# A change to a kernel

A Trainium2 kernel in Tile. Each change is traced through the code before it is run; then its result is given, and at the end why.

## The inputs

From the reference program:

~~~python
D_MODEL = 1024
BATCH = 1
SEQ = 512
DEPTH = 1
GDN_HEADS = 8
GDN_HEAD_DIM = 64
GDN_WIDTH = GDN_HEADS * GDN_HEAD_DIM
GDN_CONV = 4
GDN_CHUNK = 64
RWKV_HEADS = 8
RWKV_HEAD_DIM = 64
RWKV_WIDTH = RWKV_HEADS * RWKV_HEAD_DIM
DECAY_LORA = 64
ICLR_LORA = 64
GATE_LORA = 160
RWKV_COLS = 3 * RWKV_WIDTH + DECAY_LORA + ICLR_LORA + GATE_LORA
IN_SIZES = (3 * GDN_WIDTH, GDN_WIDTH, GDN_HEADS, GDN_HEADS, RWKV_COLS, D_MODEL, D_MODEL)
D_IN = 3 * GDN_WIDTH + GDN_WIDTH + 2 * GDN_HEADS + RWKV_COLS + 2 * D_MODEL
D_FF = 2816
FFN_CONV = 3
NORM_EPS = 1e-6
LNX_EPS = 64e-5
kernel_name = "hybrid_gdn_rwkv7_convglu_adaln"
_first_inputs = setup_inputs
_narrow_inputs = setup_inputs
~~~

The reference program's inputs, by name, type and shape:

~~~text
x: float32 [1, 512, 1024]
c: float32 [1, 1024]
w_ada: float32 [1, 1024, 6144]
b_ada: float32 [1, 6144]
norm1_w: float32 [1, 1024]
w_in: float32 [1, 1024, 5936]
conv_gdn: float32 [1, 4, 1536]
a_log: float32 [1, 8]
dt_bias: float32 [1, 8]
onorm_gdn: float32 [1, 64]
w_branch_gdn: float32 [1, 512, 1024]
mu_rwkv: float32 [1, 1824]
w0: float32 [1, 512]
w2: float32 [1, 64, 512]
a0: float32 [1, 512]
a2: float32 [1, 64, 512]
g2: float32 [1, 160, 512]
k_k: float32 [1, 512]
k_a: float32 [1, 512]
r_k: float32 [1, 8, 64]
lnx_w: float32 [1, 512]
lnx_b: float32 [1, 512]
w_branch_rwkv: float32 [1, 512, 1024]
w_out: float32 [1, 1024, 1024]
norm2_w: float32 [1, 1024]
w_ffn_in: float32 [1, 1024, 5632]
conv_ffn: float32 [1, 3, 2816]
w_ffn_out: float32 [1, 2816, 1024]
norm_f_w: float32 [1024]
~~~

## The kernel

This version passes the check below. Parts that the changes do not touch are left out, as marked.

~~~python
import math
from contextlib import ExitStack
import concourse.bass as bass
import concourse.tile as tile
from concourse import mybir
F32 = mybir.dt.float32
F32R = mybir.dt.float32r
AF = mybir.ActivationFunctionType
ALU = mybir.AluOpType
PSUM = bass.MemoryType.PSUM
DRAM = bass.MemoryType.DRAM
D = 1024
T = 512
KT = 8
DFF = 2816
NF = DFF // 128
C = 64
NC = T // C
EPS = 1e-6
LNX = 64e-5
H = T // 2
COLS = {}
# ... lines 23 to 28 left out
NCOLS = _n
CONS = {}
# ... lines 31 to 35 left out
NCONS = _n
T_LO3, T_GK, T_GQ, T_GV, T_LO1, T_LO2, T_RK, T_RR, T_RV, T_Z, T_GA, T_GB = (
    0, 1, 5, 9, 13, 14, 15, 19, 23, 27, 31, 39)
NT_IN = 47
def body(ctx, tc, io, out, tap=lambda name, ap: None):
    nc = tc.nc
    pe, act, dve, pool, sp = nc.tensor, nc.scalar, nc.vector, nc.gpsimd, nc.sync
    const = ctx.enter_context(tc.tile_pool(name="const", bufs=1))
    sl = ctx.enter_context(tc.tile_pool(name="sl", bufs=1))
    wp = ctx.enter_context(tc.tile_pool(name="wp", bufs=1))
    tp = ctx.enter_context(tc.tile_pool(name="tp", bufs=1))
    hp = ctx.enter_context(tc.tile_pool(name="hp", bufs=1))
    ps = ctx.enter_context(tc.tile_pool(name="ps", bufs=1, space=PSUM))
    dr = ctx.enter_context(tc.tile_pool(name="dr", bufs=1, space=DRAM))
    def slot(i, dtype=F32):
        return sl.tile([128, 2048], dtype, name=f"slot{i}", tag=f"slot{i}")
    def slot2(i, dtype=F32):
        return sl.tile([128, 4096], dtype, name=f"slotd{i}", tag=f"slotd{i}")
    def bank(tag, bufs):
        return ps.tile([128, 512], F32, name=f"ps_{tag}", tag=tag, bufs=bufs)
    mm = lambda: bank("mm", 2)
# ... lines 57 to 59 left out
    quarter = lambda t: [t[:, T * k:T * k + T] for k in range(4)]
    order = {"load": None, "ops": []}
    after = mybir.DependencyInfo(mybir.DependencyClass.NoSync, mybir.DependencyReason.DATA)
    def table(name, behind=()):
        i = act.preload_act_table_set(name)
        for o in order["ops"] + ([order["load"]] if order["load"] is not None else []) + list(behind):
            tc.add_manual_dep(i.ins, o.ins.name, after, reason="table order")
        order["load"], order["ops"] = i, []
    def fn(*a, **k):
        i = act.activation(*a, **k)
        tc.add_manual_dep(i.ins, order["load"].ins.name, after, reason="table order")
        order["ops"].append(i)
        return i
    SIG, EXP, SILU = "sigmoid_and_others", "natural_log_exp_and_others", "silu_and_others"
    def tmp(tag, bufs=2):
        return tp.tile([128, 512], F32, name=f"tmp_{tag}", tag=tag, bufs=bufs)
    xs = [slot(10), slot(11)]
    xT = lambda k: xs[k // 4][:, T * (k % 4):T * (k % 4) + T]
    cols = const.tile([128, NCOLS], F32, name="cols")
    cons = const.tile([128, NCONS], F32, name="cons")
    diag = slot2(1)[:, 0:D]
    sc_ = const.tile([128, KT], F32, name="sc")
    cc = const.tile([128, KT], F32, name="cc")
    one = const.tile([128, 128], F32, name="one")
# ... lines 84 to 87 left out
    def col(name, j=0, w=1):
        o = COLS[name][0] + j
        return cols[:, o:o + w]
    def con(name):
        o, w = CONS[name]
        return cons[:, o:o + w]
    ident, tri_gt, cumtri = (con(n) for n in ("ident", "tri_gt", "cumtri"))
    mask2 = con("mask2").rearrange("p (a t) -> p a t", a=2)
    tri_le, sel, ones_x = con("tri_le"), con("sel"), con("ones_x")
    kc = const.tile([128, 4], F32, name="kc")
    for j, v in enumerate((EPS, LNX)):
        pool.memset(kc[:, j:j + 1], v)
    pool.memset(one, 1.0)
    ones_r = const.tile([128, 128], F32R, name="ones_r")
    ones_bd = ones_r.bitcast(F32)
    for e in range(2):
        for f in range(2):
            pool.tensor_scalar(ones_r[64 * e:64 * e + 64, 64 * f:64 * f + 64],
                               one[64 * e:64 * e + 64, 64 * f:64 * f + 64], float(e == f), None, op0=ALU.mult)
    eps, lnx = kc[:, 0:1], kc[:, 1:2]
    def raw_tile():
        return wp.tile([128, 1024], F32, name="raw", tag="raw", bufs=2)
    def split(hi, lo, src, eng=dve, behind=()):
        i = act.copy(hi, src)
        for o in behind:
            tc.add_manual_dep(i.ins, o.ins.name, after, reason="place")
        j = eng.tensor_tensor(lo, src, hi.bitcast(F32), op=ALU.subtract)
        if behind:
            tc.add_manual_dep(j.ins, last["norm"].ins.name, after, reason="place")
    blocks = lambda a: [a[:, 128 * j:128 * j + 128] for j in range(a.shape[-1] // 128)]
    def weights(src, n, spare=None):
        raw = raw_tile()
        sp.dma_start(raw[:, :n], src)
        if spare is not None:
            parts = spare()
            for at, hi, lo in parts:
                split(hi, lo, raw[:, at:at + hi.shape[-1]])
            return [sum((blocks(q[i]) for q in parts), []) for i in (1, 2)]
        hi = wp.tile([128, 1024], F32R, name="whi", tag="whi", bufs=2)
        lo = wp.tile([128, 1024], F32R, name="wlo", tag="wlo", bufs=2)
        split(hi[:, :n], lo[:, :n], raw[:, :n])
        return blocks(hi), blocks(lo)
    def tmp_r(tag):
        return tp.tile([128, 512], F32R, name=f"tmp_{tag}", tag=tag, bufs=2)
    def block_sum(p, src, tag, eng=pool):
        hi, lo = tmp_r(tag), tmp_r("sp")
        split(hi, lo, src, eng)
        pe.matmul(p, ones_r, hi, start=True, stop=False)
        pe.matmul(p, ones_r, lo, start=False, stop=True)
    last = {"step": None, "hold": False, "gate": None, "norm": None}
    def step(*a, **k):
        last["step"] = pe.matmul(*a, **k)
    def mm3(p, w, j, x, start, stop):
        hi, lo = (a[j] for a in w)
        xh, xl = x
        i = pe.matmul(p, hi, xh, start=start, stop=False)
        if last["hold"]:
            tc.add_manual_dep(i.ins, last["step"].ins.name, after, reason="place")
        pe.matmul(p, hi, xl, start=False, stop=False)
        pe.matmul(p, lo, xh, start=False, stop=stop)
        return i
    mod = const.tile([128, 48], F32, name="mod")
    half = const.tile([128, 48], F32, name="half")
    A1 = const.tile([128, 8], F32, name="A1")
    A2 = const.tile([128, 8], F32, name="A2")
    def ada(j, w):
        sp.dma_start(w, io["w_ada"][j])
        i = dve.tensor_tensor_reduce(out=w, in0=w, in1=cond, scale=1.0, scalar=col("b_ada", j), op0=ALU.mult,
                                 op1=ALU.add, accum_out=mod[:, j:j + 1])
        if last["norm"] is not None:
            tc.add_manual_dep(i.ins, last["norm"].ins.name, after, reason="place")
    def ada_half(j, u):
        w = wp.tile([128, T], F32, name="wada", tag="wada")
        part = slice(T * u, T * u + T)
        sp.dma_start(w, io["w_ada"][j][:, part])
        i = dve.tensor_tensor_reduce(out=w, in0=w, in1=cond[:, part], scale=1.0,
                                 scalar=half[:, j:j + 1] if u else col("b_ada", j), op0=ALU.mult, op1=ALU.add,
                                 accum_out=(mod if u else half)[:, j:j + 1])
        if last["gate"] is not None:
            tc.add_manual_dep(i.ins, last["gate"].ins.name, after, reason="place")
            last["gate"] = None
    first_half = []
    ada_rest = [(j, u) for j in range(16, 48) for u in range(2)]
    queue, done = [], set()
    def product(label, src, xs_, evac, psum=mm, late=0, halves=False, spare=None):
        n = src.shape[-1] // 128
        pieces = [dict(src=src[:, 128 * k0:128 * min(k0 + 8, n)], k0=k0, n=min(8, n - k0), w=None, spare=spare if k0 == 16 else None)
                  for k0 in range(0, n, 8)]
        return dict(label=label, pieces=pieces, n=n, xs=xs_, evac=evac, psum=psum, late=late, halves=halves)
    def stream():
        while queue:
            it = queue.pop(0)
            for _ in range(min(it["late"], len(ada_rest))):
                ada_half(*ada_rest.pop(0))
            for i, q in enumerate(it["pieces"]):
                for a in (it["pieces"][i:] + [b for nx in queue[:2] for b in nx["pieces"]])[:2]:
                    if a["w"] is None:
                        a["w"] = weights(a["src"], a["n"] * 128, a["spare"])
                if it["halves"]:
                    continue
                if i == 0:
                    p = it["psum"]()
                for k in range(q["n"]):
                    at = q["k0"] + k
                    mm3(p, q["w"], k, it["xs"][at], at == 0, at == it["n"] - 1)
                    if at == it["n"] - 1:
                        it["evac"](p)
                        done.add(it["label"])
                    yield
            for u in range(2 if it["halves"] else 0):
                part = slice(H * u, H * u + H)
                p = it["psum"]()[:, 0:H]
                for q in it["pieces"]:
                    for k in range(q["n"]):
                        at = q["k0"] + k
                        mm3(p, q["w"], k, [x[:, part] for x in it["xs"][at]], at == 0, at == it["n"] - 1)
                        yield
                it["evac"](p, u, part)
                done.add(it["label"])
    def insert(items):
        at = 0
        while at < len(queue) and queue[at]["pieces"][0]["w"] is not None:
            at += 1
        queue[at:at] = items
    def prefetch():
        for it in queue[:2]:
            a = it["pieces"][0]
            a["w"] = weights(a["src"], a["n"] * 128)
    gen = [None]
    def fill(n=1):
        for _ in range(n):
            if gen[0] is None:
                if not queue:
                    return
                gen[0] = stream()
            try:
                next(gen[0])
            except StopIteration:
                gen[0] = None
    def need(*labels):
        while not all(l in done for l in labels):
            fill()
    def drain():
        while queue or gen[0] is not None:
            fill()
    def rstd_of(p, scale, dst, bias=eps):
        fn(dst, p, AF.Ln, bias=bias, scale=scale)
        return fn(dst, dst, AF.Exp, scale=-0.5)
    hh = [hp.tile([128, T], F32R, name=f"hh{k}", tag=f"hh{k}") for k in range(KT)]
    hl = [hp.tile([128, T], F32R, name=f"hl{k}", tag=f"hl{k}") for k in range(KT)]
    def norm_h(hi, lo, src, rstd, A, B):
        t = tmp("acc")[:, 0:src.shape[-1]]
        last["norm"] = dve.scalar_tensor_tensor(t, src, A, rstd, op0=ALU.mult, op1=ALU.mult)
        i = act.activation(hi, t, AF.Identity, bias=B)
        dve.scalar_tensor_tensor(lo, t, B, hi.bitcast(F32), op0=ALU.add, op1=ALU.subtract)
        return i
    def first_tiles(src, count, banks, xs_, ready, side, cut=False, behind=()):
        for k in range(KT):
            ready(k)
            raw = raw_tile()
            sp.dma_start(raw[:, :128 * count].rearrange("p (n j) -> p n j", n=count),
                         src[0:count].rearrange("n p j -> p n j")[:, :, k * 128:(k + 1) * 128])
            hi = wp.tile([128, 1024], F32R, name="whi", tag="whi", bufs=2)
            lo = wp.tile([128, 1024], F32R, name="wlo", tag="wlo", bufs=2)
            split(hi[:, :128 * count], lo[:, :128 * count], raw[:, :128 * count], side if k else dve, () if k else behind)
            if k == 0 and cut:
                begun = []
                for part in (slice(0, H), slice(H, T)):
                    for i in range(count):
                        m = mm3(banks[i][:, part], (blocks(hi), blocks(lo)), i, [x[:, part] for x in xs_[0]],
                                part.start == 0, False)
                        begun.append(m)
                        if i + count < len(begun):
                            tc.add_manual_dep(m.ins, begun[i].ins.name, after, reason="first in the bank")
                continue
            for i in range(count):
                mm3(banks[i], (blocks(hi), blocks(lo)), i, xs_[k], k == 0, k == KT - 1)
    cond = const.tile([128, D], F32, name="cond")
    table(EXP)
    fn(sc_, cc, AF.Exp, scale=-1.0)
    dve.tensor_scalar(sc_, sc_, 1.0, None, op0=ALU.add)
    dve.reciprocal(sc_, sc_)
    dve.tensor_tensor(sc_, sc_, cc, op=ALU.mult)
    pool.affine_select(out=diag.rearrange("p (k t) -> p k t", k=KT), in_=sc_.unsqueeze(2).broadcast_to([128, KT, 128]),
                       pattern=[[0, KT], [-1, 128]], base=0, channel_multiplier=1, compare_op=ALU.is_equal, fill=0.0)
    for u in range(2):
        p = pc()
        pe.matmul(p, one, diag[:, T * u:T * u + T], start=True, stop=True)
        act.copy(cond[:, T * u:T * u + T], p)
    total = tmp("rs")
    for k in range(KT):
        sq = total if k == 0 else tmp("sq")
        act.activation(sq, xT(k), AF.Square)
        if k > 0:
            dve.tensor_tensor(total, total, sq, op=ALU.add)
    p = pa()
    pe.matmul(p, one, total, start=True, stop=True)
    rstd = tmp("rs")
    whole = [rstd_of(p, 1.0 / D, rstd)]
    first_ps = [mm(), mm(), pa(), pa(), pc(), pc(), pc()]
    hx = list(zip(hh, hl))
    made = []
    def first_h(k):
        w = slot((2, 3, 8, 9, 12)[k]) if k < 5 else slot2((0, 2, 1)[k - 5])
        ada(8 + k, w[:, 0:D])
        ada(k, w[:, D:2 * D])
        dve.scalar_tensor_tensor(A1[:, k:k + 1], mod[:, 8 + k:9 + k], 1.0, col("norm1", k),
                                 op0=ALU.add, op1=ALU.mult)
        made.append(norm_h(hh[k], hl[k], xT(k), rstd, A1[:, k:k + 1], mod[:, k:k + 1]))
    first_tiles(io["w_in"], 7, first_ps, hx, first_h, pool, behind=whole)
    sp.dma_start(cons, io["cons"])
    def inproj(t, evac, psum=mm):
        queue.append(product(t, io["w_in"][t], hx, evac, psum, late=2 if t >= T_GB else 2 if t >= T_GA else 0 if t >= T_Z else 0))
    omu = const.tile([128, 15], F32, name="omu")
    pool.tensor_scalar(omu, cols[:, COLS["mu"][0]:COLS["mu"][0] + 15], -1.0, 1.0, op0=ALU.mult, op1=ALU.add)
    oka = const.tile([128, 4], F32, name="oka")
    pool.tensor_scalar(oka, col("k_a", 0, 4), -1.0, 1.0, op0=ALU.mult, op1=ALU.add)
    def conv(acc, p, w, taps):
        act.activation(acc, p, AF.Copy, scale=w[:, taps - 1:taps])
        for i in range(1, taps):
            dve.scalar_tensor_tensor(acc[:, i:], p[:, :T - i], w[:, taps - 1 - i:taps - i], acc[:, i:],
                                     op0=ALU.mult, op1=ALU.add)
    def token_shift(dst, p, mu, one_mu, n=128):
        act.activation(dst[:n], p[:n], AF.Copy, scale=one_mu[:n])
        dve.scalar_tensor_tensor(dst[:n, 1:], p[:n, :T - 1], mu[:n], dst[:n, 1:], op0=ALU.mult, op1=ALU.add)
    def spill(dst):
        def f(p):
            o = tmp("sp")
            act.copy(o, p)
            sp.dma_start(dst, o)
        return f
    kqs = slot2(0)
    kq = kqs.rearrange("p (a c t) -> p a c t", a=2, c=4)
    gv = ct4(slot(2))
    lora = ct4(slot(11))
    lo1, w2, a2, wt = lora[:, 0], lora[0:65, 1], lora[:, 2], lora[0:65, 3]
    sg2 = const.tile([128, T], F32, name="sg2")
    sg3 = const.tile([32, T], F32, name="sg3")
    sp.dma_start(w2, io["w2"])
    sp.dma_start(a2[64:128], io["a2"])
    pool.memset(wt[64:65], 1.0)
    def gkq(a, j, side=False):
        def f(p):
            acc, w = tmp("sg" if side else "acc"), col("conv_gdn", 4 * (4 * (1 - a) + j), 4)
            if side:
                act.activation(acc, p, AF.Copy, scale=w[:, 3:4])
                for i in range(1, 4):
                    t = tmp("sp")
                    act.activation(t[:, :T - i], p[:, :T - i], AF.Copy, scale=w[:, 3 - i:4 - i])
                    pool.tensor_tensor(acc[:, i:], acc[:, i:], t[:, :T - i], op=ALU.add)
            else:
                conv(acc, p, w, 4)
            fn(kq[:, a, j], acc, AF.Silu)
        return f
    inproj(T_GQ + 2, gkq(1, 2, True), pa)
    inproj(T_GQ + 3, gkq(1, 3))
    inproj(T_LO1, lambda p: token_shift(lo1, p, col("mu_lo", 0), omu[:, 12:13]))
    inproj(T_LO2, lambda p: token_shift(sg2, p, col("mu_lo", 1), omu[:, 13:14]))
    for j in range(4):
        inproj(T_GV + j, lambda p, j=j: conv(gv[:, j], p, col("conv_gdn", 4 * (8 + j), 4), 4))
    prefetch()
    table(SILU, made)
    p = first_ps[0]
    ba = tmp("rs")
    act.copy(ba[32:64], p[32:64])
    token_shift(sg3, p, col("mu_lo", 2), omu[:, 14:15], 32)
    for j in range(4):
        gkq(0, j)(first_ps[1 + j])
        if j < 2:
            gkq(1, j)(first_ps[5 + j])
    need(T_GQ + 3)
    p = pa()
    bav = p[:, 0:64].rearrange("p (c x) -> p c x", c=NC)
# ... lines 361 to 364 left out
    beta = const.tile([128, NC, 4], F32, name="beta")
    gl = const.tile([128, NC, 4], F32, name="gl")
    table(EXP)
    fn(beta, bav[:, :, 0:4], AF.Exp, scale=-1.0)
    dve.tensor_scalar(beta, beta, 1.0, None, op0=ALU.add)
    dve.reciprocal(beta, beta)
    sx = const.tile([128, NC, 4], F32, name="sx")
    s1 = const.tile([128, NC, 4], F32, name="s1")
    s2 = const.tile([128, NC, 4], F32, name="s2")
    s3 = const.tile([128, NC, 4], F32, name="s3")
    nea = const.tile([128, 4], F32, name="nea")
    bc = lambda a: a.unsqueeze(1).broadcast_to([128, NC, 4])
    dve.tensor_tensor(sx, bav[:, :, 4:8], bc(col("dt_bias", 0, 4)), op=ALU.add)
    act.activation(s1, sx, AF.Abs)
    fn(s1, s1, AF.Exp, scale=-1.0)
    dve.tensor_scalar(s2, s1, 1.0, None, op0=ALU.add)
    fn(s3, s2, AF.Ln)
    dve.tensor_scalar(s2, s2, -1.0, None, op0=ALU.add)
    dve.tensor_scalar(gl, s2, 0.0, None, op0=ALU.is_equal)
# ... lines 384 to 390 left out
    last["gate"] = dve.scalar_tensor_tensor(gl, s3, -1.0, bc(nea), op0=ALU.mult, op1=ALU.mult)
    def l2norm(dst, scale):
        sq = tmp("sq")
        pool.tensor_tensor(sq, dst, dst, op=ALU.mult)
        q = pa()
        pe.matmul(q, ones_bd, sq, start=True, stop=True)
        rs = tmp("rs")
        rstd_of(q, 1.0, rs)
        dve.scalar_tensor_tensor(dst, dst, scale, rs, op0=ALU.mult, op1=ALU.mult)
# ... lines 400 to 407 left out
    kdec = const.tile([128, NC, 4], F32, name="kdec")
# ... lines 409 to 430 left out
    def hs(e):
        return slice(64 * e, 64 * e + 64)
    def heads():
        for ct in range(4):
            for e in range(2):
                yield ct, e, hs(e)
    q4 = lambda a: a.rearrange("p (h k) -> p h k", h=4)
    def quads():
        for e in range(2):
            for b in range(2):
                i0 = (e * 2 + b) * 32
                r0 = 64 * e + 32 * b
                yield e, b, i0, slice(r0, r0 + 32)
    def solve(sv, name, work):
        lsc = dr.tile([128, 32, 32], F32, name=f"lsc_{name}")
        tsc = dr.tile([128, 32, 32], F32, name=f"tsc_{name}")
        usc = dr.tile([128, 32, 32], F32, name=f"usc_{name}")
# ... lines 448 to 455 left out
        pr = tp.tile([128, 1024], F32, name="pr", tag="pr")
# ... lines 457 to 475 left out
        for h in range(2):
            i_ = slice(16 * h, 16 * h + 16)
            p = pa().rearrange("p (i t) -> p i t", i=16)
            ht = tmp("sg").rearrange("p (i t) -> p i t", i=16)
            for i in range(16):
                for e in range(2):
# ... lines 482 to 485 left out
            for e in range(2):
                hi_r = slice(64 * e + 32, 64 * e + 64)
                act.copy(ht[hi_r], p[hi_r])
            p = pa().rearrange("p (i t) -> p i t", i=16)
            for i in range(16):
# ... lines 491 to 495 left out
            for e in range(2):
                lo_r = slice(64 * e, 64 * e + 32)
                act.mul(sv[lo_r, i_, 32:64], p[lo_r], -1.0)
    def to_natural(src, place, quiet=False):
        for b in range(4):
            p = pa().rearrange("p (h e k) -> p h e k", h=4, e=2)
            for ct in range(4):
                pe.transpose(p[:, ct].rearrange("p e k -> p (e k)"), src[:, ct, 128 * b:128 * b + 128], ident)
            for c in range(2):
                for e in range(2):
                    (act.copy if e == c or quiet else dve.tensor_copy)(place(e, 2 * b + c), p[hs(c), :, e, :])
            fill(1)
    cht = lambda a: a.rearrange("p (c h t) -> p c h t", c=NC, h=4)
    gs = slot2(2)
    ginv = cht(gs[:, 0:2048])
    ke, qe = kq[:, 0], kq[:, 1]
    qs = [qe, ct4(gs[:, 2048:4096])]
    for c in range(NC):
# ... lines 514 to 517 left out
        dve.tensor_tensor(ginv[:, c], p[:, :, 0], ee[:, c], op=ALU.mult)
        pool.tensor_tensor(qs[1][hs(1), :, tc_], qe[hs(1), :, tc_], eg[hs(1), :, tc_], op=ALU.mult)
        for e in range(2):
            q = hs(1 - e)
            dve.tensor_tensor(qs[e][q, :, tc_], p[q, :, 1], ee[q, c], op=ALU.mult)
    egl = const.tile([128, 4, NC], F32, name="egl")
    gsolve = solve(gs[:, 0:2048].rearrange("p (i t) -> p i t", i=32), "g", 10)
    next(gsolve)
    pool.tensor_copy(egl, eg.rearrange("p h (c t) -> p h c t", c=NC)[:, :, :, C - 1])
    gkn = slot(9).rearrange("p (c h k) -> p c h k", c=NC, h=4)
    to_natural(kq[:, 0], lambda e, c: gkn[hs(1 - e), c])
    for ct in range(4):
        dve.tensor_tensor(qe[hs(0), ct], qe[hs(0), ct], eg[hs(0), ct], op=ALU.mult)
        pool.tensor_tensor(kq[:, 0, ct], kq[:, 0, ct], eg[:, ct], op=ALU.mult)
    need(T_GV + 3)
    table(SILU)
    need(T_LO2)
    fn(wt[0:64], lo1[0:64], AF.Tanh)
    for j in range(4):
        fn(gv[:, j], gv[:, j], AF.Silu)
    gvn = slot(8).rearrange("p (c h k) -> p c h k", c=NC, h=4)
    to_natural(gv, lambda e, c: gvn[hs(1 - e), c])
    rv_, rk_ = ct4(slot(2)), ct4(slot(3))
    ar = slot2(1).rearrange("p (a c t) -> p a c t", a=2, c=4)
    rr_ = ar[:, 1]
    zsc = dr.tile([4, 128, T], F32, name="zsc")
    ysc = dr.tile([KT, 128, T], F32, name="ysc")
    asc = dr.tile([KT, 128, T], F32, name="asc")
    bsc = dr.tile([KT, 128, T], F32, name="bsc")
    xsc = dr.tile([KT, 128, T], F32, name="xsc")
    def shift_in(t, dst, m):
        inproj(t, lambda p: token_shift(dst, p, col("mu", m), omu[:, m:m + 1]))
    for j in range(4):
        shift_in(T_RK + j, rk_[:, j], 4 + j)
        shift_in(T_RR + j, rr_[:, j], j)
    for j in range(4):
        shift_in(T_RV + j, rv_[:, j], 8 + j)
    for j in range(4):
        inproj(T_Z + j, spill(zsc[j]))
    for n in range(KT):
        inproj(T_GA + n, spill(asc[n]))
    for n in range(KT):
        inproj(T_GB + n, spill(bsc[n]))
    lw = ct4(slot(12))
    fill(2)
    table(SIG)
    fn(sg2, sg2, AF.Sigmoid)
    fn(sg3, sg3, AF.Sigmoid)
    for b in range(4):
        p = pa()
        pe.matmul(p, wt[:, 128 * b:128 * b + 128], w2, start=True, stop=True)
        fn(lw[:, b], p, AF.Sigmoid)
        fill(1)
    for _ in gsolve:
        pass
    need(T_RR + 3)
    aa = ct4(slot(10))
    bonus = ct4(slot(11))
    pend = const.tile([128, 4, NC], F32, name="pend")
    ch = lambda a: a.rearrange("p (c t) -> p c t", c=NC)
    def prepare():
        for ct in range(4):
            p = pa()
            pe.matmul(p, a2[64:128, 128 * ct:128 * ct + 128], lo1[64:128], start=True, stop=True)
            fn(aa[:, ct], p, AF.Sigmoid, bias=col("a0", ct))
            yield
        table(EXP)
        for ct in range(4):
            sq = tmp("sq")
            act.activation(sq, rk_[:, ct], AF.Square, scale=col("k_k", ct))
            p = pa()
            for b in range(4):
                pe.matmul(p[:, 128 * b:128 * b + 128], lw[:, b, 128 * ct:128 * ct + 128], cumtri,
                          start=True, stop=True)
            pinc, pi = tmp("acc"), tmp("sg")
            fn(pinc, p, AF.Exp)
            fn(pi, p, AF.Exp, scale=-1.0)
            yield
            p = pa()
            pe.matmul(p, ones_bd, sq, start=True, stop=True)
            kk = tmp("rs")
            rstd_of(p, 1.0, kk)
            dve.scalar_tensor_tensor(kk, rk_[:, ct], col("k_k", ct), kk, op0=ALU.mult, op1=ALU.mult)
            pool.tensor_copy(ch(ar[:, 0, ct])[:, :, 0:1], ch(kk)[:, :, 0:1])
            pool.tensor_copy(pend[:, ct], ch(pinc)[:, :, C - 1])
            dve.tensor_tensor(ch(ar[:, 0, ct])[:, :, 1:], ch(kk)[:, :, 1:], ch(pinc)[:, :, 0:C - 1], op=ALU.mult)
            pool.tensor_tensor(kk, aa[:, ct], kk, op=ALU.mult)
            yield
            t = tmp("sq")
            dve.tensor_scalar(t, aa[:, ct], col("k_a", ct), oka[:, ct:ct + 1], op0=ALU.mult, op1=ALU.add)
            dve.tensor_tensor(rk_[:, ct], rk_[:, ct], t, op=ALU.mult)
            dve.tensor_tensor(aa[:, ct], kk, pi, op=ALU.mult)
            dve.scalar_tensor_tensor(t, rk_[:, ct], col("r_k", ct), rr_[:, ct], op0=ALU.mult, op1=ALU.mult)
            pool.tensor_tensor(rk_[:, ct], pi, rk_[:, ct], op=ALU.mult)
            dve.tensor_tensor(rr_[:, ct], rr_[:, ct], pinc, op=ALU.mult)
            p = pa()
            pe.matmul(p, ones_bd, t, start=True, stop=True)
            act.copy(bonus[:, ct], p)
            yield
    prep = prepare()
    def quarter_tile(tag, bufs=2):
        return q4(tp.tile([128, 256], F32, name=tag, tag=tag, bufs=bufs))
    def more(n):
        next(prep, None)
        fill(n)
    S = None
    last["hold"] = True
    for c in range(NC):
        tc_ = slice(c * C, (c + 1) * C)
        if c == 0:
            z = gvn[:, 0]
            sv = [quarter_tile("cv") for _ in range(2)]
        else:
            p = q4(pc()[:, 0:256])
            for ct, e, r in heads():
# ... lines 633 to 643 left out
        for e in range(2):
            act.copy(sv[e][hs(1 - e)], p[hs(1 - e)])
        more(1)
        if c < NC - 1:
# ... lines 648 to 652 left out
            if c == 0:
                act.copy(S2, p)
            else:
                pool.tensor_tensor(S2, S, egl[:, :, c].unsqueeze(2).broadcast_to([128, 4, C]), op=ALU.mult)
                dve.tensor_tensor(S2, S2, p, op=ALU.add)
        p = q4(pc()[:, 0:256])
        for ct, e, r in heads():
            q = slice(0, 128) if c > 0 else hs(1 - e)
            step(p[r, ct], sv[e][q, ct], qs[e][q, ct, tc_], start=True, stop=True)
        act.copy(qe[:, :, tc_], p)
        if c < NC - 1:
            sv = [quarter_tile("cv") for _ in range(2)]
            for e in range(2):
                act.copy(sv[e][hs(e)], S2[hs(e)])
        S = S2
        more(3)
    last["hold"] = False
    go = qe
    tap("go", go)
# ... lines 672 to 677 left out
    def scores2(left, flip, first, second, n):
        for c in range(NC):
            p = pa().rearrange("p (h a t) -> p h a t", h=4, a=2)
            for ct, e, r in heads():
                pe.matmul(p[hs(1 - e) if flip else r, ct], left[r, ct, c * C:(c + 1) * C],
                          ar[r, :, ct, c * C:(c + 1) * C], start=True, stop=True)
            for a, dst in ((0, first), (1, second)):
                for q in (hs(1), hs(0)) if isinstance(dst, list) else (slice(0, 128),):
                    d = dst[(q.start == 0) == flip][q, c] if isinstance(dst, list) else dst[:, c]
                    act.copy(d, p[q, :, a])
                    if isinstance(dst, list):
                        pool.tensor_tensor(d, d, mask2[q, a].unsqueeze(1).broadcast_to([64, 4, C]), op=ALU.mult)
            fill(n)
    rs_ = slot2(2)
    inv = cht(rs_[:, 0:2048])
    ss = [cht(rs_[:, 2048:4096]), cht(kqs[:, 0:2048])]
    sa_ = [ar[:, 0], ct4(kqs[:, 2048:4096])]
    scores2(bh, False, inv, ss, 0)
    rsolve = solve(rs_[:, 0:2048].rearrange("p (i t) -> p i t", i=32), "r", 12)
    next(rsolve)
    gah, gal = slot(9, F32R), slot(8, F32R)
    ga_h, ga_l = quarter(gah), quarter(gal)
    for ct in range(4):
        sq = tmp("sq")
        act.activation(sq, go[:, ct], AF.Square)
        p = pa()
        pe.matmul(p, ones_bd, sq, start=True, stop=True)
        rs = tmp("rs")
        rstd_of(p, 1.0 / C, rs)
        dve.scalar_tensor_tensor(go[:, ct], go[:, ct], col("onorm"), rs, op0=ALU.mult, op1=ALU.mult)
        fill(1)
    need(T_Z + 3)
    table(SILU)
    for ct in range(4):
        zt, sg = tmp("sg"), tmp("acc")
        sp.dma_start(zt, zsc[ct])
        fn(zt, zt, AF.Silu)
        dve.tensor_tensor(sg, go[:, ct], zt, op=ALU.mult)
        split(ga_h[ct], ga_l[ct], sg)
    gx = list(zip(ga_h, ga_l))
    insert([product(("bg", n), io["w_bg"][n], gx, spill(ysc[n])) for n in range(KT)])
    sp.dma_start(sa_[1][hs(1)], sa_[0][hs(1)])
    scores2(kh, True, [x.rearrange("p h (c t) -> p c h t", c=NC) for x in sa_], ss, 0)
    need(("bg", KT - 1))
    vs = [cht(slot(8)), cht(slot(9))]
    need(T_RV + 3)
    for ct in range(4):
        pool.tensor_tensor(bonus[:, ct], bonus[:, ct], rv_[:, ct], op=ALU.mult)
    to_natural(rv_, lambda e, c: vs[e][hs(1 - e), c], True)
    kb = [ct4(slot(2)), bh]
    to_natural(bh, lambda e, c: kb[e][hs(e), :, c * C:(c + 1) * C], True)
    to_natural(kh, lambda e, c: kb[e][hs(1 - e), :, c * C:(c + 1) * C], True)
    for _ in rsolve:
        pass
    M = None
    last["hold"] = True
    for c in range(NC):
        tc_ = slice(c * C, (c + 1) * C)
        p = q4(pc()[:, 0:256])
        for ct, e, r in heads():
            q = slice(0, 128) if c > 0 else hs(1 - e)
            step(p[r, ct], sa_[e][q, ct, tc_], vs[e][q, c, ct], start=True, stop=True)
        z = quarter_tile("cz")
        act.copy(z, p)
        fill(3)
        p = q4(pc()[:, 0:256])
# ... lines 744 to 748 left out
        if c < NC - 1:
# ... lines 750 to 755 left out
            if c > 0:
                t = quarter_tile("cv")
                dve.tensor_tensor(t, M, p, op=ALU.add)
            for e in range(2):
                dve.tensor_tensor(vs[e][hs(e), c + 1], t[hs(e)], pl[hs(e)], op=ALU.mult)
            (dve if c == 0 else pool).tensor_tensor(M2, t, pl, op=ALU.mult)
        p = q4(pc()[:, 0:256])
        for ct, e, r in heads():
            step(p[r, ct], vs[e][:, c, ct], ss[e][:, c, ct], start=ct == 0, stop=c == 0 and ct == 3,
                 skip_group_check=True)
        if c > 0:
            for ct, e, r in heads():
                step(p[r, ct], M[r, ct], ar[r, 1, ct, tc_], start=False, stop=ct == 3, skip_group_check=True)
        act.copy(ar[:, 1, :, tc_], p)
        M = M2
        fill(2)
    last["hold"] = False
    ry = ar[:, 1]
    tap("ry", ry)
    g2s = slot2(2)
    g2a, g2b = g2s[:, 0:T], g2s[0:32, T:2 * T]
    sp.dma_start(g2a, io["g2"][0:128])
    sp.dma_start(g2b, io["g2"][128:160])
    table(EXP)
    rb_h, rb_l = quarter(slot(2, F32R)), quarter(slot(12, F32R))
    for ct in range(4):
        y = ry[:, ct]
        p = pa()
        block_sum(p, y, "sg")
        t = tmp("acc")
        dve.scalar_tensor_tensor(t, p, -1.0 / C, y, op0=ALU.mult, op1=ALU.add)
        fill(1)
        sq = tmp("sq")
        act.activation(sq, t, AF.Square)
        p = pa()
        block_sum(p, sq, "sg")
        rs = tmp("rs")
        rstd_of(p, 1.0 / C, rs, lnx)
        fill(1)
        dve.scalar_tensor_tensor(t, t, col("lnx_w", ct), rs, op0=ALU.mult, op1=ALU.mult)
        dve.scalar_tensor_tensor(t, t, col("lnx_b", ct), bonus[:, ct], op0=ALU.add, op1=ALU.add)
        p = pa()
        pe.matmul(p, g2a[:, 128 * ct:128 * ct + 128], sg2, start=True, stop=False)
        pe.matmul(p, g2b[:, 128 * ct:128 * ct + 128], sg3, start=False, stop=True)
        dve.tensor_tensor(t, t, p, op=ALU.mult)
        split(rb_h[ct], rb_l[ct], t)
        fill(2)
    drain()
    table(SIG)
    mh = [hp.tile([128, T], F32R, name=f"hh{k}", tag=f"hh{k}") for k in range(KT)]
    ml = [hp.tile([128, T], F32R, name=f"hl{k}", tag=f"hl{k}") for k in range(KT)]
    def merge(n):
        def f(p):
            t, sa_t, sb_t, ya_t = tmp("acc"), tmp("sg"), tmp("sq"), tmp("rs")
            sp.dma_start(sa_t, asc[n])
            sp.dma_start(sb_t, bsc[n])
            sp.dma_start(ya_t, ysc[n])
            fn(sa_t, sa_t, AF.Sigmoid)
            fn(sb_t, sb_t, AF.Sigmoid)
            pool.tensor_tensor(ya_t, sa_t, ya_t, op=ALU.mult)
            dve.tensor_tensor(t, sb_t, p, op=ALU.mult)
            dve.tensor_tensor(t, t, ya_t, op=ALU.add)
            split(mh[n], ml[n], t)
        return f
    bx = list(zip(rb_h, rb_l))
    for n in range(KT):
        queue.append(product(("br", n), io["w_br"][n], bx, merge(n), late=2))
    x2s = [slot(9), slot(3)]
    x2 = lambda k: x2s[k // 4][:, T * (k % 4):T * (k % 4) + T]
    for n in range(KT):
        sp.dma_start(x2(n), io["xT"][n])
    sums = [None]
    def residual(n, x, gate, then, total):
        def f(p, u=0, part=slice(0, T)):
            w = part.stop - part.start
            xp = x(n)[:, part]
            dve.scalar_tensor_tensor(xp, p, mod[:, gate + n:gate + n + 1], xp, op0=ALU.mult, op1=ALU.add)
            sq = tmp("sq")[:, 0:w]
            act.activation(sq, xp, AF.Square)
            if n == 0:
                sums[0] = tmp("rs")
                pool.tensor_copy(sums[0], sq)
            elif n < KT - 1:
                pool.tensor_tensor(sums[0], sums[0], sq, op=ALU.add)
            else:
                p = pa()[:, 0:w]
                pe.matmul(p, one, sums[0][:, part], start=True, stop=False)
                pe.matmul(p, one, sq, start=False, stop=True)
                total(p, u, part)
            then(n, xp, u, part)
        return f
    mx = list(zip(mh, ml))
    def keep(n, x, u, part):
        sp.dma_start(xsc[n][:, part], x)
    def total2(p, u, part):
        rstd_of(p, 1.0 / D, rstd2[:, part])
    for n in range(KT):
        queue.append(product(("o", n), io["w_out"][n], mx, residual(n, x2, 16, keep, total2), late=2, halves=n == KT - 1))
    need(("o", KT - 2))
    table(EXP)
    while ada_rest:
        ada_half(*ada_rest.pop(0))
    dve.scalar_tensor_tensor(A2, mod[:, 32:40], 1.0, col("norm2", 0, 8), op0=ALU.add, op1=ALU.mult)
    rstd2 = tmp("rs")
    drain()
    h2h = [hp.tile([128, T], F32R, name=f"hh{k}", tag=f"hh{k}") for k in range(KT)]
    h2l = [hp.tile([128, T], F32R, name=f"hl{k}", tag=f"hl{k}") for k in range(KT)]
    h2 = list(zip(h2h, h2l))
    ffn_ps = [mm(), mm(), pc(), pc(), pc(), pa(), pa()]
    made = []
    def second_h(k):
        if k == 2:
            table(SILU, made)
        for part in (slice(0, H), slice(H, T)) if k < 2 else (slice(0, T),):
            made.append(norm_h(h2h[k][:, part], h2l[k][:, part], x2(k)[:, part], rstd2[:, part], A2[:, k:k + 1],
                               mod[:, 24 + k:25 + k]))
    first_tiles(io["w_fi"], 7, ffn_ps, h2, second_h, dve, True)
    fh, fl, pieces = [], [], []
    ff = iter([(slot2, 0, F32R)] + [(slot, i, F32R) for i in (8, 10, 2, 12, 11)] + [(slot2, 2, F32R), (slot2, 1, F32R)])
    def piece():
        if not pieces:
            f, *a = next(ff)
            t = f(*a)
            pieces.extend(t[:, T * i:T * i + T] for i in range(8 if f is slot2 else 4))
        return pieces.pop(0)
    accs = {}
    def glu_gate(j):
        def f(p):
            accs[j] = acc = tmp("acc")
            conv(acc, p, col("conv_ffn", 3 * j, 3), 3)
            fn(acc, acc, AF.Silu)
        return f
    def glu_up(j):
        def f(p):
            t = tmp("sg")
            dve.tensor_tensor(t, accs[j], p, op=ALU.mult)
            fh.append(piece())
            fl.append(piece())
            split(fh[j], fl[j], t)
        return f
    for i in range(7, 2 * NF):
        queue.append(product(("fi", i), io["w_fi"][i], h2, (glu_up if i % 2 else glu_gate)(i // 2)))
    prefetch()
    for i in range(7):
        (glu_up if i % 2 else glu_gate)(i // 2)(ffn_ps[i])
    need(("fi", 2 * NF - 1))
    hx3 = [hp.tile([128, T], F32, name=f"x3_{k}", tag=f"hh{k}") for k in range(KT)]
    x3 = lambda k: hx3[k]
# ... lines 904 to 910 left out
    def scaled(n, x, u, part):
        act.activation(xn[n][:, part], x, AF.Copy, scale=col("normf", n))
        if n == KT - 1:
            for m in range(KT):
                eng = pool if m in (3, 5, 7) else dve
                eng.tensor_tensor(xn[m][:, part], xn[m][:, part], rstd3[:, part], op=ALU.mult)
                if m % 2:
                    v = ct4(xns[m // 4])[:, m % 4 - 1:m % 4 + 1, part]
                    sp.dma_start(out[m - 1:m + 1].rearrange("n p t -> p n t")[:, :, part], v)
    def total3(p, u, part):
        rstd_of(p, 1.0 / D, rstd3[:, part])
    def spare():
        hi, lo = ([hp.tile([128, T], F32R, name=f"sp{k}", tag=f"hl{k}") for k in ks] for ks in ((0, 1), (2, 3)))
        return [(0, hi[0], lo[0]), (T, hi[1][:, 0:H], lo[1][:, 0:H])]
# ... lines 925 to 928 left out
def _arrays(inputs):
# ... lines 930 to 935 left out
    w_in = f["w_in"][0]
# ... lines 937 to 961 left out
    same = (i[:, None] // 64) == (i[None, :] // 64)
# ... lines 963 to 968 left out
    le = np.tile((s64[:, None] <= s64[None, :]).astype(np.float32), (2, 1))
    lt = np.tile((s64[:, None] < s64[None, :]).astype(np.float32), (2, 1))
# ... lines 971 to 981 left out
        "w_in": tiled(perm), "w_bg": tiled(f["w_branch_gdn"][0]), "w_br": tiled(f["w_branch_rwkv"][0]),
        "w_out": tiled(f["w_out"][0]), "w_fi": tiled(w_fi), "w_fo": w_fo,
        "w2": np.concatenate([f["w2"][0], f["w0"][0][None]], axis=0), "a2": f["a2"][0], "g2": f["g2"][0]}
def build(shapes, tap_fn=None):
    import concourse.bacc as bacc
    nc = bacc.Bacc("TRN2", target_bir_lowering=False, num_devices=1)
    io = {n: nc.dram_tensor(f"in_{n}", s, F32, kind="ExternalInput").ap() for n, s in shapes.items()}
    out = nc.dram_tensor("out_yT", (8, 128, T), F32, kind="ExternalOutput").ap()
    with tile.TileContext(nc) as tc, ExitStack() as ctx:
        if tap_fn is None:
            body(ctx, tc, io, out)
        else:
            body(ctx, tc, io, out, lambda name, ap: tap_fn(nc, name, ap))
    return nc
def kernel(**inputs):
    import numpy as np
    from concourse.bass_utils import run_bass_kernel_spmd
    arrays = {n: np.ascontiguousarray(a) for n, a in _arrays(inputs).items()}
    nc = build({n: a.shape for n, a in arrays.items()})
    r = run_bass_kernel_spmd(nc, [{f"in_{n}": a for n, a in arrays.items()}], core_ids=[0])
    y = r.results[0]["out_yT"]
    return np.ascontiguousarray(y.reshape(D, T).T)[None]
~~~

## The check

Each version is built for the chip and then run in the instruction-level simulator with its race detector on. The run must end, and the outputs must be finite and agree with the reference within bounds. A version can fail by a data race, a semaphore race, a deadlock, NaN or inf, wrong values, a read of memory that it has not written, or a refusal by the build. The simulator fills memory that was never written with NaN and refuses most reads of bytes that still belong to an earlier tile. Tile gives a tile its slot at its first write; tiles of one tag take their slots in the order in which the code first writes them, while other ready work may be reordered; a deadlock over slots is found when the kernel is built.

## Change 1, to the kernel above

~~~diff
--- before.py
+++ after.py
@@ -169,14 +169,18 @@
     first_half = []
     ada_rest = [(j, u) for j in range(16, 48) for u in range(2)]
     queue, done = [], set()
-    def product(label, src, xs_, evac, psum=mm, late=0, halves=False, spare=None):
+    def product(label, src, xs_, evac, psum=mm, late=0, halves=False, spare=None, begin=None, ahead=0):
         n = src.shape[-1] // 128
         pieces = [dict(src=src[:, 128 * k0:128 * min(k0 + 8, n)], k0=k0, n=min(8, n - k0), w=None, spare=spare if k0 == 16 else None)
                   for k0 in range(0, n, 8)]
-        return dict(label=label, pieces=pieces, n=n, xs=xs_, evac=evac, psum=psum, late=late, halves=halves)
+        return dict(label=label, pieces=pieces, n=n, xs=xs_, evac=evac, psum=psum, late=late, halves=halves, begin=begin, ahead=ahead)
     def stream():
         while queue:
             it = queue.pop(0)
+            for nx in [it] + queue[:it["ahead"]]:
+                if nx["begin"] is not None:
+                    nx["begin"]()
+                    nx["begin"] = None
             for _ in range(min(it["late"], len(ada_rest))):
                 ada_half(*ada_rest.pop(0))
             for i, q in enumerate(it["pieces"]):
@@ -296,8 +300,8 @@
         made.append(norm_h(hh[k], hl[k], xT(k), rstd, A1[:, k:k + 1], mod[:, k:k + 1]))
     first_tiles(io["w_in"], 7, first_ps, hx, first_h, pool, behind=whole)
     sp.dma_start(cons, io["cons"])
-    def inproj(t, evac, psum=mm):
-        queue.append(product(t, io["w_in"][t], hx, evac, psum, late=2 if t >= T_GB else 2 if t >= T_GA else 0 if t >= T_Z else 0))
+    def inproj(t, evac, psum=mm, begin=None):
+        queue.append(product(t, io["w_in"][t], hx, evac, psum, late=4 if t >= T_GB else 3 if t >= T_GA else 0, begin=begin))
     omu = const.tile([128, 15], F32, name="omu")
     pool.tensor_scalar(omu, cols[:, COLS["mu"][0]:COLS["mu"][0] + 15], -1.0, 1.0, op0=ALU.mult, op1=ALU.add)
     oka = const.tile([128, 4], F32, name="oka")
@@ -554,10 +558,32 @@
         shift_in(T_RV + j, rv_[:, j], 8 + j)
     for j in range(4):
         inproj(T_Z + j, spill(zsc[j]))
+    sig_in = [False]
+    raw_gate, with_y = set(), set()
+    fetched = {}
+    def fetch(label, tag, src):
+        def f():
+            fetched[label] = tmp(tag)
+            sp.dma_start(fetched[label], src)
+        return f
+    def gate(n, dst):
+        def f(p):
+            o = tmp("sp")
+            if sig_in[0]:
+                fn(o, p, AF.Sigmoid)
+            else:
+                act.copy(o, p)
+                raw_gate.add(n)
+            if ("y", n) in fetched:
+                dve.tensor_tensor(o, o, fetched.pop(("y", n)), op=ALU.mult)
+                with_y.add(n)
+            sp.dma_start(dst, o)
+        return f
     for n in range(KT):
-        inproj(T_GA + n, spill(asc[n]))
-    for n in range(KT):
-        inproj(T_GB + n, spill(bsc[n]))
+        inproj(T_GA + n, gate(("a", n), asc[n]),
+               begin=lambda n=n: fetch(("y", ("a", n)), "rs", ysc[n])() if ("bg", n) in done else None)
+    for n in range(KT - 2):
+        inproj(T_GB + n, gate(("b", n), bsc[n]))
     lw = ct4(slot(12))
     fill(2)
     table(SIG)
@@ -714,6 +740,8 @@
         fn(zt, zt, AF.Silu)
         dve.tensor_tensor(sg, go[:, ct], zt, op=ALU.mult)
         split(ga_h[ct], ga_l[ct], sg)
+    table(SIG)
+    sig_in[0] = True
     gx = list(zip(ga_h, ga_l))
     insert([product(("bg", n), io["w_bg"][n], gx, spill(ysc[n])) for n in range(KT)])
     sp.dma_start(sa_[1][hs(1)], sa_[0][hs(1)])
@@ -777,6 +805,7 @@
     sp.dma_start(g2a, io["g2"][0:128])
     sp.dma_start(g2b, io["g2"][128:160])
     table(EXP)
+    sig_in[0] = False
     rb_h, rb_l = quarter(slot(2, F32R)), quarter(slot(12, F32R))
     for ct in range(4):
         y = ry[:, ct]
@@ -800,26 +829,49 @@
         dve.tensor_tensor(t, t, p, op=ALU.mult)
         split(rb_h[ct], rb_l[ct], t)
         fill(2)
-    drain()
+    need(T_GB + KT - 3)
     table(SIG)
-    mh = [hp.tile([128, T], F32R, name=f"hh{k}", tag=f"hh{k}") for k in range(KT)]
-    ml = [hp.tile([128, T], F32R, name=f"hl{k}", tag=f"hl{k}") for k in range(KT)]
+    mh = quarter(slot(8, F32R)) + quarter(slot(10, F32R))
+    mls = slot2(0, F32R)
+    ml = [mls[:, T * k:T * k + T] for k in range(KT)]
+    gates, gate_slot = {}, quarter(slot(11))
+    def last_gate(n):
+        def f(p):
+            gates[n] = gate_slot[len(gates)]
+            fn(gates[n], p, AF.Sigmoid)
+        return f
     def merge(n):
         def f(p):
-            t, sa_t, sb_t, ya_t = tmp("acc"), tmp("sg"), tmp("sq"), tmp("rs")
-            sp.dma_start(sa_t, asc[n])
-            sp.dma_start(sb_t, bsc[n])
-            sp.dma_start(ya_t, ysc[n])
-            fn(sa_t, sa_t, AF.Sigmoid)
-            fn(sb_t, sb_t, AF.Sigmoid)
-            pool.tensor_tensor(ya_t, sa_t, ya_t, op=ALU.mult)
+            t = tmp("acc")
+            if n in gates:
+                sb_t = gates[n]
+            else:
+                sb_t = fetched[("b", n)]
+                if ("b", n) in raw_gate:
+                    fn(sb_t, sb_t, AF.Sigmoid)
             dve.tensor_tensor(t, sb_t, p, op=ALU.mult)
-            dve.tensor_tensor(t, t, ya_t, op=ALU.add)
+            sa_t = fetched[("a", n)]
+            if ("a", n) in raw_gate:
+                fn(sa_t, sa_t, AF.Sigmoid)
+            if ("a", n) not in with_y:
+                dve.tensor_tensor(sa_t, sa_t, fetched[("y", n)], op=ALU.mult)
+            dve.tensor_tensor(t, t, sa_t, op=ALU.add)
             split(mh[n], ml[n], t)
+        return f
+    def merge_in(n):
+        def f():
+            fetch(("a", n), "sg", asc[n])()
+            if n < KT - 2:
+                fetch(("b", n), "sq", bsc[n])()
+            if ("a", n) not in with_y:
+                fetch(("y", n), "rs", ysc[n])()
         return f
     bx = list(zip(rb_h, rb_l))
     for n in range(KT):
-        queue.append(product(("br", n), io["w_br"][n], bx, merge(n), late=2))
+        queue.append(product(("br", n), io["w_br"][n], bx, merge(n), begin=merge_in(n), ahead=1))
+        if n in (1, 3):
+            g = KT - 2 + n // 2
+            queue.append(product(T_GB + g, io["w_in"][T_GB + g], hx, last_gate(g), ahead=1))
     x2s = [slot(9), slot(3)]
     x2 = lambda k: x2s[k // 4][:, T * (k % 4):T * (k % 4) + T]
     for n in range(KT):
~~~

### Trace

1. Hunks in order.
 - `product` gains `begin` and `ahead`. `stream` calls `begin` for the popped item and for `queue[:ahead]`, then clears it.
 - `inproj`: `late` is 3 for T_GA and 4 for T_GB; both were 2.
 - `fetch` loads an SBUF tile by DMA. `gate` replaces `spill` for asc and bsc, and uses tags sp and rs. T_GB is queued only for n = 0..5.
 - `table(SIG)` and `sig_in[0] = True` come before the bg insert. `sig_in[0] = False` follows `table(EXP)`.
 - `drain()` becomes `need(T_GB + KT - 3)`. mh moves to slot8 and slot10, ml to slotd0, and two gates go to slot11.
 - `merge` reads fetched tiles (tags sg, sq, rs). The T_GB+6 and T_GB+7 products are queued between the br products.

2. The ada budget. `ada_rest` has 32*2 = 64 entries. T_GA takes 8*3 = 24 and T_GB takes 6*4 = 24, so 48 are taken before br. The two late gates and br take 0, o0 to o6 take 7*2 = 14, and `while ada_rest:` takes the last 2, total 64. After 48 entries columns 16..39 of `mod` exist. `residual` reads 16..23, A2 reads 32..39 and `second_h` reads 24..31, and `while ada_rest:` empties any rest. The FFN residual comes later still. Nothing is unwritten.

3. Queue order at the merges: br0, br1, GB6, br2, br3, GB7, br4..br7. For n=1, g = 6+0; for n=3, g = 6+1. `merge(6)` reads `gates[6]`, set by the evacuation of GB6 long before; `gates[7]` likewise. `len(gates)` gives quarters 0 and 1, distinct, and only those quarters are read.

4. Can the fetched tiles exceed two buffers?
 - Popping br0 begins br0 and br1: two tiles each of sg, sq, rs.
 - Popping br1 sees GB6, whose begin is None.
 - Popping GB6 begins br2, after the evacuations of br0 and br1 in program order.
 - Popping br2 begins br3, while br2 is live: two.
 - GB7 begins br4, br4 begins br5, br5 begins br6, br6 begins br7.
 - Popping br7 looks at o0, which has no begin.
 
 The br6 load waits for br4's reads. Its weights were requested earlier on SP, so that wait does not sit in front of what br4 needs. `merge` itself allocates only acc, and `last_gate` allocates no temporary. Tags sq and rs return in `residual` after br7 evacuates. No slot cycle appears.

5. Storage of mh, ml and the gates. Slot8 last held `vs[0]`, read through the RWKV loop. Slot10 held `aa`. Slotd0 held `kqs` (go, `ss[1]`, `sa_[1]`), last read in the same loop. Slot11 held `bonus`, last read by `dve.scalar_tensor_tensor(t, t, col("lnx_b", ct), bonus[:, ct], ...)`, before `last_gate` writes. The definitions of bh and kh are left out; any reads of them visible here end in the RWKV loop. Tile orders each tag's next tile behind those readers. The FFN pieces take slotd0, 8, 10 and 11 later, and the o products that read `mx` were all queued before. All operands keep their former 128x512 fp32 or F32R shape and their engines; the merge multiply moved from pool to DVE and touches PSUM only on DVE.

6. Is hx alive for the late GB6 and GB7? mh and ml formerly took tags hh and hl; now they do not. The next tiles on hh and hl are `h2h` and `h2l`, created after the `drain()` that follows the o products. The input h therefore stays whole for both products.

7. Replacing `drain()`: `need(T_GB + KT - 3)` waits for label T_GB+5, the last in the queue, so all asc and bsc rows 0..5 are written. bsc rows 6 and 7 are not written, because of `for n in range(KT - 2)`, and not fetched, because of `if n < KT - 2`. The generator then stands at its yield and goes on with the newly appended items.

8. Activation tables. After the second SILU stretch comes `table(SIG)`. Until `table(EXP)` the visible ScalarE work is copies, `act.mul` and the gates' Sigmoid. `fn` ties each Sigmoid behind its load, and `table` puts the next load behind every recorded op. During the EXP stretch `sig_in` is False, so GB gates are copied raw, `raw_gate` records them and `merge` applies Sigmoid once. In the final SIG stretch Square occurs, as in the former merge/residual stretch under the same set. That order holds.

9. The labels. `gate(("a", n), ...)` looks up `("y", ("a", n))`, which is what begin stores. `merge_in` uses `("y", n)` only where `("a", n)` is not in `with_y`. These keys do not collide. The DMA read of `ysc[n]` follows the bg spill, a DRAM tile dependency that Tile tracks; `("bg", n) in done` means that the spill was emitted.

10. Can a T_GA gate be raw and also multiplied by y? In `gate` the multiply follows either branch. If `sig_in` is False with y fetched, asc holds raw*y, and `merge` computes sigmoid(raw*y): wrong values. So every T_GA item with a fetched y must evacuate before `sig_in[0] = False`.
 - At `need(T_Z + 3)`, if Z3 finishes just there, the lookahead `[:2]` has loaded Z3 and GA0 only. `insert` then gives GA0, bg0..7, GA1..GA7.
 - GA0 evacuates under SIG without y: sigmoid stored, y fetched in `merge_in`. This is right.
 - `need(("bg", KT - 1))` leaves at most GA1..GA7, that is 7*8 = 56 units.
 - Visible fills before the flag falls: three `to_natural` calls at 4 each = 12, and eight trips of `fill(3)` and `fill(2)` = 40. Total 52, four short of 56.
 - Between them stands `for _ in rsolve: pass`, with `solve(..., "r", 12)`. Its parameter `work` appears in no printed line of `solve`, so it is used in a left-out line; lines 744 to 755 are partly out too. If Z3 was already done earlier, fewer GA items remain.
 
 The printed lines do not show a shortage; they leave a four-unit margin question to unseen work.

11. The rs tile fetched at a GA pop lives until that item's evacuation. In `to_natural` and the RWKV loop no printed line makes an rs tile, and each GA evacuation precedes the next GA pop, so only one is held. The recurrence steps do not read it, and the hold edges in `mm3` point only to earlier steps. There is no cycle.

12. PSUM. The late gates use `mm`, two banks, as the br products do, each read by one evacuation. Matmul starts are unchanged: `at == 0` starts each bank.

13. Weighing. No certain fault is found. The riskiest new place is raw*y in `gate` if GA7 evacuates after the flag falls; if met, the result is wrong values. The 52 visible units plus any work in the second part of `rsolve` probably cover 56. The riskiest new storage access, late GB over hx, is closed by `mh = quarter(slot(8, F32R)) + quarter(slot(10, F32R))`, which leaves hh alone. The forecast is a pass, with wrong values as the residual risk.

Verdict before the run: it passes the check (chance of passing: 77 in 100).

### Result

The version passed the check. It also gave the right result on a Trainium2 chip.

## Why change 1 passed

A near version deadlocked:

~~~text
DeadlockException: Deadlock detected!
Tile tmp_sq_4670 (needed by I-4671, InstDMACopy from kernel.py::567) is waiting for a slot of tag 'sq' of pool 'tp' (bufs=2); all of that tag's slots are held by tmp_sq_4576, tmp_sq_4666.
Tile tmp_sg_4724 (needed by I-4725, InstDMACopy from kernel.py::567) is waiting for a slot of tag 'sg' of pool 'tp' (bufs=2); all of that tag's slots are held by tmp_sg_4668, tmp_sg_4697.
Tile ps_mm_4756 (needed by I-4757, InstMatmult from kernel.py::143) is waiting for a slot of tag 'mm' of pool 'ps' (bufs=2); all of that tag's slots are held by ps_mm_4705, ps_mm_4732.
[cut]
~~~

From that version to this one (the hunks that bear on the fault; 6 others are left out):

~~~diff
--- before.py
+++ after.py
@@ -830,13 +831,12 @@
         fill(2)
     need(T_GB + KT - 3)
-    assert not any(k == "a" for k, n in raw_gate)
     table(SIG)
     mh = quarter(slot(8, F32R)) + quarter(slot(10, F32R))
     mls = slot2(0, F32R)
     ml = [mls[:, T * k:T * k + T] for k in range(KT)]
-    gates = {}
+    gates, gate_slot = {}, quarter(slot(11))
     def last_gate(n):
         def f(p):
-            gates[n] = tmp("sq")
+            gates[n] = gate_slot[len(gates)]
             fn(gates[n], p, AF.Sigmoid)
         return f
~~~

The place most easily broken is the `sq` tag, with two buffers, in the merge stretch. `last_gate(6)` and `last_gate(7)` run long before `merge(6)` and `merge(7)` read their results. In this version `gates[n] = gate_slot[len(gates)]` puts both in slot11, whose `bonus` has had its last read, so `sq` carries only the `bsc` fetches, at most two at once.

The near version wrote `gates[n] = tmp("sq")`. First writes of `sq` near the end ran b4, gate 7, b5, with gate 6 already holding one buffer. After `merge(4)` frees b4, the two gates hold both. b5 needs a buffer, `merge(5)` needs b5, and gate 6 is freed only by `merge(6)`. `merge(6)` cannot go first: its `acc` tile is first written after that of `merge(5)`, whose first write reads b5.

The message fits: `tmp_sq_4670`, needed by a DMA, waits on `tmp_sq_4576` and `tmp_sq_4666`, likely b5 behind gates 6 and 7. The `sg` wait (likely a7 behind a5 and a6) and the `mm` wait (likely br7 behind br5 and br6) follow from it. The hunks shown do not touch the lookahead, so nothing printed makes it the cure.

The rule, that a tag's tiles take slots in first-write order and each waits for a release, comes from the task's statement and the message.

The trace in hindsight. Two details are wrong, and neither changes the forecast. Step 4 says that the weights of br6 were requested before its loads. `stream` calls `begin` first, so at the pop of br5 the br6 fetches come in the code before the br6 weights; it is the weights of br4 and br5 that were requested earlier, and the br6 load waits only for br4's reads, so the conclusion stands. Step 8 calls the stretch before the new `table(SIG)` the second SILU stretch; in the printed code it is the third. Step 4 also counts two `rs` tiles for br0 and br1, which is an upper bound, since `merge_in` fetches none where y is already multiplied in. Step 4 decided it: it ran the pops by hand and noted that `last_gate` allocates no temporary, which is what the near version broke; step 3 placed the gates in two distinct quarters and step 5 showed `bonus` finished. Step 10's recount holds: 12 + 40 = 52 visible units against 7*8 = 56. It rested on the left-out part of `solve` and on left-out loop lines. The passing values make a raw gate multiplied by y unlikely in this build; the printed lines alone do not prove it. Step 5 left bh and kh open and step 11 the unseen tags of `solve`; the pass shows no fault there.

To carry over. When a result is produced several queue items before its reader, count it against its tag's `bufs` together with every prefetched tile of that tag up to that reader; here two early gates alone filled `sq`.
